# A change to a kernel

A Trainium2 kernel in Tile. Each change is traced through the code before it is run; then its result is given, and at the end why.

## The inputs

From the reference program:

~~~python
D_MODEL = 1024
BATCH = 1
SEQ = 256
DEPTH = 2
GLA_HEADS = 4
GLA_DK = 128
GLA_DV = 128
GLA_QK = GLA_HEADS * GLA_DK
GLA_V = GLA_HEADS * GLA_DV
GLA_GATE_RANK = 16
GLA_GATE_NORM = 16.0
GLA_CHUNK = 64
GMLP_GROUPS = 4
GMLP_GROUP_CH = 128
GMLP_WIDTH = GMLP_GROUPS * GMLP_GROUP_CH
GMLP_CHUNK = 128
MOBA_HEADS = 4
MOBA_HD = 128
MOBA_W = MOBA_HEADS * MOBA_HD
MOBA_BLOCK = 256
MOBA_TOPK = 3
MOBA_QBLOCK = 64
ROPE_THETA = 500000.0
ROPE_DIMS = MOBA_HD // 4
N_BRANCH = 3
BRANCH_W = 512
D_FF = 4 * D_MODEL
IN_COLS = 2 * GLA_QK + 2 * GLA_V + GLA_GATE_RANK + 2 * GMLP_WIDTH + 3 * MOBA_W + N_BRANCH * D_MODEL
DEEPNORM_ALPHA = (2 * DEPTH) ** 0.25
DEEPNORM_BETA = (8 * DEPTH) ** -0.25
LN_EPS = 1e-5
RMS_EPS = 1e-6
kernel_name = 'hybrid_gla_gmlp_moba_deepnorm'
_drawn_inputs = setup_inputs
def setup_inputs(seed: int = 0) -> dict:
    key = jax.random.key(seed)
    ks = jax.random.split(key, 20)
    L, D = DEPTH, D_MODEL
    nrm = lambda k, shape, s: jax.random.normal(k, shape, jnp.float32) * s
    offset = jax.random.randint(ks[1], (BATCH, 1), 0, 1024, dtype=jnp.int32)
    return {
        'x': nrm(ks[0], (BATCH, SEQ, D), 1.0),
        'positions': offset + jnp.arange(SEQ, dtype=jnp.int32)[None, :],
        'w_in': nrm(ks[2], (L, D, IN_COLS), D ** -0.5),
        'w_gate_up': nrm(ks[3], (L, GLA_GATE_RANK, GLA_QK), GLA_GATE_RANK ** -0.5),
        'b_gate': nrm(ks[4], (L, GLA_QK), 0.1),
        'gla_norm_w': 1.0 + nrm(ks[5], (L, GLA_DV), 0.02),
        'gmlp_ln_g': 1.0 + nrm(ks[6], (L, GMLP_WIDTH), 0.02),
        'gmlp_ln_b': nrm(ks[7], (L, GMLP_WIDTH), 0.02),
        'gmlp_w_s': nrm(ks[8], (L, GMLP_GROUPS, GMLP_CHUNK, GMLP_CHUNK), 0.5 * GMLP_CHUNK ** -0.5),
        'gmlp_b_s': 1.0 + nrm(ks[9], (L, GMLP_GROUPS, GMLP_CHUNK), 0.1),
        'w_branch': nrm(ks[10], (L, N_BRANCH, BRANCH_W, D), BRANCH_W ** -0.5),
        'w_out': nrm(ks[11], (L, D, D), DEEPNORM_BETA * D ** -0.5),
        'ln1_g': 1.0 + nrm(ks[12], (L, D), 0.02),
        'ln1_b': nrm(ks[13], (L, D), 0.02),
        'w_ff1': nrm(ks[14], (L, D, D_FF), D ** -0.5),
        'w_ff2': nrm(ks[15], (L, D_FF, D), DEEPNORM_BETA * D_FF ** -0.5),
        'ln2_g': 1.0 + nrm(ks[16], (L, D), 0.02),
        'ln2_b': nrm(ks[17], (L, D), 0.02),
    }
def setup_inputs(seed=0):
    import zlib
    import numpy as np
    out = dict(_drawn_inputs(seed))
    spreads = {}
    factors = {'w_gate_up': 3.166,
     'b_gate': 7.951,
     'gla_norm_w': 26.077,
     'gmlp_ln_g': 48.112,
     'gmlp_ln_b': 48.605,
     'gmlp_b_s': 3.113}
    for name, (base, spread) in spreads.items():
        noise = np.random.default_rng([zlib.crc32(name.encode()), seed]).standard_normal(out[name].shape)
        drawn = base * np.exp(spread * noise) if base else spread * noise
        out[name] = __import__('jax').numpy.asarray(drawn.astype(out[name].dtype))
    for name, factor in factors.items():
        out[name] = (out[name] * factor).astype(out[name].dtype)
    return out
~~~

## The kernel

This version passes the check below. Parts that the changes do not touch are left out, as marked.

~~~python
from contextlib import ExitStack
import numpy as np
import concourse.bass as bass
import concourse.tile as tile
from concourse import mybir
from concourse._compat import with_exitstack
F32 = mybir.dt.float32
F32R = mybir.dt.float32r
I32 = mybir.dt.int32
U8 = mybir.dt.uint8
AF = mybir.ActivationFunctionType
OP = mybir.AluOpType
AX = mybir.AxisListType
D = 1024
# ... lines 15 to 17 left out
NT = 2
H = 4
C_GQ, C_GK, C_GV, C_GG, C_LR, C_U, C_V, C_MQ, C_MK, C_MV, C_GL = (
    0, 512, 1024, 1536, 2048, 2064, 2576, 3088, 3600, 4112, 4624)
IN_COLS = 7696
ALPHA = (2 * L) ** 0.25
LN_EPS = 1e-5
RMS_EPS = 1e-6
SCALE = 128 ** -0.5
NEG = -3.0e38
# ... lines 28 to 34 stand in the diff
        self.first = self.last = None
class Unit:
    def __init__(self, pe, post, uses):
        self.pe, self.post, self.uses, self.start = pe, post, uses, None
@with_exitstack
def block_kernel(ctx, tc, ins, out):
    nc = tc.nc
    ctx.enter_context(tc.manual_schedule())
    sb = ctx.enter_context(tc.tile_pool(name="sb", bufs=1))
    psum = ctx.enter_context(tc.tile_pool(name="psum", bufs=1, space=bass.MemoryType.PSUM))
    def sbt(tag, width, name, bufs=1, dt=F32):
        return sb.tile([128, width], dt, tag=tag, name=name, bufs=bufs)
    def pbank(tag, name):
        return psum.tile([128, 512], F32, tag=tag, name=name, bufs=4)
    def v3(t, n):
        return t.rearrange("p (a b) -> p a b", a=n)
    x_in = ins["x"][0]
    xres = [sbt(f"xr{t}", D, f"xr{t}") for t in range(NT)]
    def load_x(t):
        for h in range(2):
            sl = slice(h * 512, (h + 1) * 512)
            nc.sync.dma_start(xres[t][:, sl], x_in[t * 128:(t + 1) * 128, sl])
    load_x(0)
    pieces = []
    units = []
    def piece(src, a, n):
        p = Piece(src, (a, n))
# ... lines 62 to 97 stand in the diff
        nc.gpsimd.memset(moba_mask[:, 128:256], 1)
        yield
        for h in range(H):
            nc.vector.tensor_scalar(gla_mask[:, h * 128:(h + 1) * 128], jp, 0.0, None, op0=OP.is_ge)
            nc.vector.memset(gla_mask[0:64, h * 128 + 64:(h + 1) * 128], 0)
        for c0 in (0, 256):
            nc.vector.tensor_scalar(moba_mask[:, c0:c0 + 128], jp, 0.0, None, op0=OP.is_le)
        yield
    def rope_tables():
        pos_i = sbt("PT", 384, "posi", bufs=2).bitcast(I32)[:32, :256]
        pos = ins["positions"]
        nc.sync.dma_start(pos_i, bass.AP(tensor=pos.tensor, offset=pos.offset, ap=[[0, 32], [1, 256]]))
        inv = sbt("inv", 1, "inv")
        nc.sync.dma_start(inv[:32], ins["rope_inv"])
        yield
        yield
        w = sbt("Rbl", 1024, "ropew")[:32].rearrange("p (a b) -> p a b", a=4)
        ang, kk, r = w[:, 0], w[:, 1], w[:, 2]
        nc.vector.tensor_copy(ang, pos_i)
        nc.vector.tensor_scalar(ang, ang, inv[:32], None, op0=OP.mult)
        TWO_PI = 2 * np.pi
        c1 = 6.28125
        rem = TWO_PI - c1
        c2 = float((np.array([rem], np.float32).view(np.uint32) & np.uint32(0xFFFFF000)).view(np.float32)[0])
        c3 = float(np.float32(rem - c2))
        magic = 12582912.0
        for tab, quarter in ((ctab, 0.25), (stab, 0.0)):
            nc.vector.tensor_scalar(kk, ang, float(np.float32(1.0 / TWO_PI)), quarter, op0=OP.mult, op1=OP.add)
            nc.vector.tensor_scalar(kk, kk, magic, None, op0=OP.add)
            nc.vector.tensor_scalar(kk, kk, magic, None, op0=OP.subtract)
            nc.vector.scalar_tensor_tensor(r, kk, -c1, ang, op0=OP.mult, op1=OP.add)
            nc.vector.scalar_tensor_tensor(r, kk, -c2, r, op0=OP.mult, op1=OP.add)
            nc.vector.scalar_tensor_tensor(r, kk, -c3, r, op0=OP.mult, op1=OP.add)
            if quarter:
                nc.vector.tensor_scalar(r, r, float(np.float32(np.pi / 2)), None, op0=OP.add)
            lim = 3.1415925
            nc.vector.tensor_scalar(r, r, lim, -lim, op0=OP.min, op1=OP.max)
            nc.scalar.activation(tab, r, AF.Sin)
            yield
        nc.vector.tensor_scalar(stab[0:16], stab[0:16], -1.0, None, op0=OP.mult)
# ... lines 138 to 140 left out
    def transpose_split(src, dst_hi, dst_lo, t, half):
        p = pbank("pw", "pT")
        for k in range(4):
            nc.tensor.transpose(p[:, k * 128:(k + 1) * 128], src[:, (half * 4 + k) * 128:(half * 4 + k + 1) * 128], ident)
        sl = (slice(None), slice(half * 4, half * 4 + 4), slice(t * 128, (t + 1) * 128))
        nc.scalar.copy(dst_hi[sl], v3(p, 4))
        nc.vector.tensor_tensor(dst_lo[sl], v3(p, 4), dst_hi[sl].bitcast(F32), op=OP.subtract)
    def residual_norm(t, acc, lnp, dst, final=False):
        g, b = lnp
        xr = xres[t]
        st = sbt("st", 12, "st", bufs=2)
        mv = sbt("mv", 3, "mvar", bufs=2)
        for h in range(2):
            sl = slice(h * 512, (h + 1) * 512)
# ... lines 155 to 160 left out
        for h in range(2):
            sl = slice(h * 512, (h + 1) * 512)
            nc.vector.scalar_tensor_tensor(xr[:, sl], xr[:, sl], mv[:, 0:1], g[:, sl], op0=OP.subtract, op1=OP.mult)
        for h in range(2):
            sl = slice(h * 512, (h + 1) * 512)
# ... lines 166 to 173 left out
        hi, lo = dst()
        for h in range(2):
            transpose_split(xr, hi, lo, t, h)
    def acc_w(o, p, x, cs, k0, start, stop):
        hi, lo = x
        n = p.shape[0]
        for i in range(n):
            k = k0 + i
            tr = [(p.hi[:, i, cs], hi[:, k, :]), (p.hi[:, i, cs], lo[:, k, :]), (p.lo[:, i, cs], hi[:, k, :])]
            for j, (w, a) in enumerate(tr):
                nc.tensor.matmul(o, w, a, start=start and i == 0 and j == 0, stop=stop and i == n - 1 and j == 2)
    def acc_s(o, b, i, x, k, t, cs, start, stop):
        hi, lo = x
        ts = slice(t * 128, (t + 1) * 128)
        tr = [(hi[:, k, ts], b.hi[:, i, cs]), (hi[:, k, ts], b.lo[:, i, cs]), (lo[:, k, ts], b.hi[:, i, cs])]
        for j, (a, w) in enumerate(tr):
            nc.tensor.matmul(o, a, w, start=start and j == 0, stop=stop and j == 2)
# ... lines 191 to 200 left out
    def build_layer(l, xT):
        w_in = ins["w_in"][l].rearrange("(k p) c -> p k c", p=128)
        st = {}
        def params_a():
            lng = sbt("Rke", 1024, "lng")
            for i, nm in enumerate(("gmlp_ln_g", "gmlp_ln_b")):
                a = ins[nm][l]
                nc.sync.dma_start(lng[:, i * 512:(i + 1) * 512],
                                    bass.AP(tensor=a.tensor, offset=a.offset, ap=[[0, 128], [1, 512]]))
            ws = sbt("RkT", 1024, "ws")
# ... lines 211 to 223 stand in the diff
                a = ins[f"ln{which}_{nm}"][l]
                t = sbt(tag, 1024, f"ln{nm}")
                nc.sync.dma_start(t, bass.AP(tensor=a.tensor, offset=a.offset, ap=[[0, 128], [1, 1024]]))
                r.append(t)
            return r
        def gmlp_v_post(t):
# ... lines 230 to 232 left out
            yield
            for _ in range(2 if t else 6):
                yield
            s6 = sbt("st", 12, "st", bufs=2)
            mv = sbt("mv", 3, "mvar", bufs=2)
            nc.vector.bn_stats(s6[:, 0:6], vs)
            nc.vector.bn_aggr(mv[:, 0:2], s6[:, 0:6])
            rstd_of(mv[:, 2:3], mv[:, 1:2], LN_EPS)
            nc.vector.scalar_tensor_tensor(vs, vs, mv[:, 0:1], st["lng"][:, 0:512], op0=OP.subtract, op1=OP.mult)
            yield
            nc.vector.scalar_tensor_tensor(vs, vs, mv[:, 2:3], st["lng"][:, 512:], op0=OP.mult, op1=OP.add)
        def gmlp_ws():
# ... lines 245 to 255 stand in the diff
            tmp = {}
            bh, bl = v3(sbt("Rbh", 1024, "bh").bitcast(F32R), 4), v3(sbt("Rbl", 1024, "bl").bitcast(F32R), 4)
            st["b"] = (bh, bl)
            for t in range(NT):
                p = pbank("ps", "pvs")
                for g in range(4):
                    sl = slice(g * 128, (g + 1) * 128)
                    nc.tensor.matmul(p[:, sl], v[:, t * 512 + g * 128:t * 512 + (g + 1) * 128], wst[:, sl],
                                     start=True, stop=True)
                tmp[t] = sbt("Rz" if t else "Rt", 1024, "vs")[:, :512]
                nc.vector.tensor_tensor(tmp[t], p, st["ws"][:, 512:], op=OP.add)
                yield
            for t in range(NT):
                ts = slice(t * 128, (t + 1) * 128)
                y = v3(tmp[t], 4)
                nc.vector.tensor_tensor(y, y, u[:, :, ts], op=OP.mult)
                nc.scalar.copy(bh[:, :, ts], y)
# ... lines 273 to 280 stand in the diff
            for i in range(2):
# ... lines 282 to 288 stand in the diff
                    nc.scalar.activation(e[:, h], pj, AF.Abs, bias=st["bg"][:, h:h + 1])
                    nc.vector.tensor_scalar(m[:, h], pj, st["bg"][:, h:h + 1], 0.0, op0=OP.add, op1=OP.min)
            yield
            ef, mf = e.rearrange("p a b -> p (a b)"), m.rearrange("p a b -> p (a b)")
            nc.scalar.activation(ef, ef, AF.Exp, scale=-1.0)
            nc.scalar.activation(ef, ef, AF.Ln, bias=1.0)
            yield
            nc.vector.tensor_tensor(mf, mf, ef, op=OP.subtract)
            bc = v3(sbt("Rke", 1024, "bcum"), 4)
            for h in range(H):
# ... lines 299 to 304 stand in the diff
            bc = st["bc"].rearrange("p a b -> p (a b)")
            q, k, v = st["gq"], st["gk"], st["gv"]
            e1 = sbt("Rt", 1024, "ep")
            nc.scalar.activation(e1, bc, AF.Exp, scale=1.0 / 16.0)
            yield
            nc.vector.scalar_tensor_tensor(q, q, SCALE, e1, op0=OP.mult, op1=OP.mult)
# ... lines 311 to 314 left out
            nc.vector.tensor_tensor(ke.rearrange("p (a b) -> p a b", b=64), b64[:, :, 63:64].to_broadcast([128, 16, 64]),
                                    b64, op=OP.subtract)
            yield
            nc.scalar.activation(ke, ke, AF.Exp, scale=1.0 / 16.0)
            nc.scalar.activation(bc, bc, AF.Exp, scale=-1.0 / 16.0)
            yield
            nc.vector.tensor_tensor(ke, ke, k, op=OP.mult)
# ... lines 322 to 333 left out
            q3, k3 = v3(q, 4), v3(k, 4)
            for t in range(NT):
                p = pbank("ps", "pat")
                ts = slice(t * 128, (t + 1) * 128)
# ... lines 338 to 340 left out
            yield
            sts = sbt("RS", 1536, "states")
            v4 = v.rearrange("p (t h d) -> p t h d", t=2, h=4)
            for n in range(3):
                t, rows = n // 2, slice((n % 2) * 64, (n % 2) * 64 + 64)
                p = pbank("ps", "pkv")
                for h in range(H):
                    nc.tensor.matmul(p[:, h * 128:(h + 1) * 128], kT4[rows, t, h, :], v4[rows, t, h, :], start=True, stop=True)
                cur = sts[:, n * 512:(n + 1) * 512]
                if n == 0:
                    nc.scalar.copy(cur, p)
                else:
                    for h in range(H):
                        sl = slice(h * 128, (h + 1) * 128)
                        nc.vector.scalar_tensor_tensor(cur[:, sl], sts[:, (n - 1) * 512 + h * 128:(n - 1) * 512 + (h + 1) * 128],
                                                       dec[:, h * 4 + n:h * 4 + n + 1], p[:, sl], op0=OP.mult, op1=OP.add)
# ... lines 357 to 401 stand in the diff
            x = st[nm].rearrange("p (a b) -> p a b", a=4)[:32]
            w = sbt("Rbl", 1024, "ropet")[:32]
            w3 = v3(w, 4)
            nc.vector.stream_shuffle(w, st[nm][:32], [(i + 16) % 32 for i in range(32)])
            nc.vector.tensor_tensor(w3, w3, stab[:, None, :].to_broadcast([32, 4, 256]), op=OP.mult)
            yield
            nc.vector.tensor_tensor(x, x, ctab[:, None, :].to_broadcast([32, 4, 256]), op=OP.mult)
            nc.vector.tensor_tensor(x, x, w3, op=OP.add)
            yield
        def moba_main():
            q3, k3 = v3(st["mq"], 4), v3(st["mk"], 4)
            v4 = st["mv"].rearrange("p (t h d) -> p t h d", t=2, h=4)
            hd = [dict() for _ in range(H)]
            def scores(h):
                p = pbank("ps", "psc")
                nc.tensor.matmul(p[:, 0:128], q3[:, h, 0:128], k3[:, h, 0:128], start=True, stop=True)
                nc.tensor.matmul(p[:, 128:384], q3[:, h, 128:256], k3[:, h, :], start=True, stop=True)
# ... lines 419 to 426 left out
            def expo(h):
                s, m = hd[h]["s"], hd[h]["m"]
                for t, sl in enumerate((slice(0, 128), slice(128, 384))):
                    nc.scalar.activation(s[:, sl], s[:, sl], AF.Exp, bias=m[:, 2 + t:3 + t], scale=SCALE,
                                         accum_out=m[:, 4 + t:5 + t])
# ... lines 432 to 442 left out
            def pv(h):
                pt = hd[h]["pt"]
                if h == 0:
                    assert "gla_done" in st
                    st["c"] = (v3(sbt("Rgv", 1024, "ch").bitcast(F32R), 4), v3(sbt("RkT", 1024, "cl").bitcast(F32R), 4))
                ch, cl = st["c"]
                p = pbank("ps", "ppv")
                nc.tensor.matmul(p[:, 0:128], v4[:, 0, h, :], pt[:, 0:128], start=True, stop=True)
                nc.tensor.matmul(p[:, 128:256], v4[:, 0, h, :], pt[:, 128:256], start=True, stop=False)
                nc.tensor.matmul(p[:, 128:256], v4[:, 1, h, :], pt[:, 256:384], start=False, stop=True)
                nc.scalar.copy(ch[:, h], p[:, 0:256])
                nc.vector.tensor_tensor(cl[:, h], p[:, 0:256], ch[:, h].bitcast(F32), op=OP.subtract)
            for i in range(H + 3):
                for f, d in ((pv, 3), (trans, 2), (scores, 0), (expo, 1)):
                    if 0 <= i - d < H:
                        f(i - d)
                if i - 1 == H - 1:
                    st["exps_done"] = True
                yield
                if i < H:
                    yield
# ... lines 464 to 474 stand in the diff
                        def pe(t=t, nm=nm, bb=bb, kh=kh):
                            if kh == 0:
                                st["ps_" + nm, t] = pbank("ps", "pS" + nm)
                            for k in range(kh * 4, kh * 4 + 4):
                                acc_s(st["ps_" + nm, t], bb[k // 2], k % 2, xT(), k, t, slice(0, 512), k == 0, k == 7)
                        add_unit(bb[kh * 2:kh * 2 + 2], pe, (lambda t=t, fin=fin: fin(t)) if kh else None)
        def fin_v(t):
# ... lines 482 to 485 left out
            side.append(g)
        def fin_copy(nm, tag):
            def fin(t):
                if t == 0:
                    st[nm] = sbt(tag, 1024, nm)
                nc.scalar.copy(st[nm][:, t * 512:(t + 1) * 512], st["ps_" + nm, t])
            return fin
        st["fin_v"] = fin_v
        st["fin_gv"] = fin_copy("gv", "Rgv")
        st["fin_mv"] = fin_copy("mv", "Rbh")
        def w_units(c0, ntile, post):
            for j in range(ntile // 2):
                bb = w_pieces(w_in, c0 + j * 256, 256)
                for kh in range(2):
                    def pe(b=bb[kh], j=j, kh=kh):
                        for i in range(2):
                            m = 2 * j + i
                            if kh == 0:
                                st["pw", c0, m] = pbank("pw", "pW")
                            acc_w(st["pw", c0, m][:, :256], b, xT(), slice(i * 128, (i + 1) * 128), kh * 4, kh == 0, kh == 1)
                    def po(j=j):
                        for i in range(2):
# ... lines 508 to 514 stand in the diff
                side.append(gmlp_ws())
            nc.scalar.activation(v3(st["u"], 4)[:, m], p, AF.Gelu)
# ... lines 517 to 529 stand in the diff
                    st["G"] = v3(sbt("G", 6144, "gates"), 24)
                G = st["G"]
                i = br * 8 + m
                if br == 1:
                    nc.scalar.activation(G[:, i], p, AF.Sigmoid)
                    return
                if "sig_from" not in st:
                    if st.get("exps_done"):
                        raw = sorted(st["raw"])
                        for a in raw:
                            nc.scalar.activation(G[:, a], G[:, a], AF.Sigmoid)
                        st["sig_from"] = True
                    else:
                        st.setdefault("raw", []).append(i)
                        nc.scalar.copy(G[:, i], p)
                        return
                nc.scalar.activation(G[:, i], p, AF.Sigmoid)
            return post
        w_units(C_GL + 1024, 8, post_gl(1))
        def branch_units(br, key, post):
            wb = ins["w_branch"][l][br].rearrange("(k p) c -> p k c", p=128)
            for j in range(4):
                b = w_pieces(wb, j * 256, 256, 4)[0]
                def pe(b=b, j=j):
                    for i in range(2):
                        st["pb", br, 2 * j + i] = pbank("pw", "pB")
                        acc_w(st["pb", br, 2 * j + i][:, :256], b, st[key], slice(i * 128, (i + 1) * 128), 0, True, True)
                def po(j=j):
                    for i in range(2):
                        post(2 * j + i, st["pb", br, 2 * j + i][:, :256])
                add_unit([b], pe, po)
        def post_bb(m, p):
# ... lines 562 to 573 stand in the diff
                    st[nm] = sbt(tag, 1024, nm)
                nc.scalar.copy(v3(st[nm], 4)[:, m], p)
# ... lines 576 to 581 stand in the diff
        w_units(C_MK, 4, post_copy("mk", "Rv", lambda: rope("mk")))
        s_units(["mv"], [C_MV])
        first_gl = len(units)
        w_units(C_GL, 8, post_gl(0))
        units[first_gl].start = lambda: side.append(moba_main())
        w_units(C_GL + 2048, 8, post_gl(2))
        def post_ba(m, p):
            G = st["G"]
            g = G[:, m]
            nc.vector.tensor_tensor(g, p, g, op=OP.mult)
            nc.gpsimd.tensor_tensor(G[:, 8 + m], G[:, 8 + m], g, op=OP.add)
        branch_units(0, "a", post_ba)
        mT = new_xT("X", 4096)
        def post_bc(m, p):
            G = st["G"]
            g = G[:, 16 + m]
            hi, lo = mT()
# ... lines 599 to 609 left out
        def out_units(bl, acc_of, x_of, start0, fin, j0=0):
# ... lines 611 to 615 left out
            def unit(t, js, hfs, post=None):
                def pe():
                    for j in js:
                        for hf in hfs:
                            mm(t, j, hf)
                add_unit([bl[j] for j in js], pe, post)
# ... lines 622 to 634 left out
        def fin_of(which, dst, final=False):
            def fin(t, hf):
                if hf == 0:
                    st["fin", t] = residual_norm(t, st["acc", which, t], st[f"ln{which}"], dst, final)
                next(st["fin", t])
                if hf == 1:
                    side.append(st["fin", t])
# ... lines 642 to 647 left out
        units[first_out].start = ln1_load
        wf1 = ins["w_ff1"][l].rearrange("(k p) c -> p k c", p=128)
        wf2 = ins["w_ff2"][l].rearrange("(k p) c -> p k c", p=128)
# ... lines 651 to 653 left out
        def new_h(j):
            t = sbt(htags[j % 5], 1024, "h").bitcast(F32R)
            st["h", j] = (v3(t[:, :512], 2), v3(t[:, 512:], 2))
        fb = [w_pieces(wf1, j * 256, 256) for j in range(NS)]
        for t in range(NT):
            for j in range(NS):
                def pe(j=j, t=t):
                    p = st["pf", j, t] = pbank("pw", "pF")
                    for k in range(8):
# ... lines 663 to 669 stand in the diff
                        yield
                        if t == 0:
                            new_h(j)
                        hi, lo = st["h", j]
                        p = pbank("pw", "pFT")
                        for i in range(2):
                            nc.tensor.transpose(p[:, i * 128:(i + 1) * 128], r[:, i * 128:(i + 1) * 128], ident)
                        ts = slice(t * 128, (t + 1) * 128)
                        pv = v3(p[:, :256], 2)
                        nc.scalar.copy(hi[:, :, ts], pv)
                        nc.vector.tensor_tensor(lo[:, :, ts], pv, hi[:, :, ts].bitcast(F32), op=OP.subtract)
                    g = tr()
                    next(g)
                    side.append(g)
                add_unit(fb[j], pe, post)
        def ff1_units(j):
            bb = w_pieces(wf1, j * 256, 256)
            for kh in range(2):
                def pe(b=bb[kh], kh=kh):
                    for i in range(2):
                        if kh == 0:
                            st["pf", j, i] = pbank("pw", "pF")
                        acc_w(st["pf", j, i][:, :256], b, x1T(), slice(i * 128, (i + 1) * 128), kh * 4, kh == 0, kh == 1)
                def post():
# ... lines 694 to 700 stand in the diff
                        nc.vector.tensor_tensor(lo[:, i], r, hi[:, i].bitcast(F32), op=OP.subtract)
                add_unit([bb[kh]], pe, post if kh else None)
        def ff2_units(j):
            bb = [piece(wf2[:, 2 * j + i:2 * j + i + 1, :], 1, 1024) for i in range(2)]
            for i in range(2):
                def pe(i=i):
                    for t in range(NT):
                        acc = acc_of(2)(t)
                        for hf in range(2):
                            acc_s(acc[hf], bb[i], 0, st["h", j], i, t, slice(hf * 512, (hf + 1) * 512), j == 0 and i == 0, False)
                add_unit([bb[i]], pe)
        first_ff = len(units)
# ... lines 713 to 717 left out
        units[first_ff].start = ln2_load
        xN = new_xT("X", 4096)
        b2 = [piece(wf2[:, k:k + 1, :], 1, 1024) for k in range(2 * (NF - NS), 2 * NF)]
        first_b2 = len(units)
        out_units(b2, acc_of(2), lambda j: (st["h", NF - NS + j // 2], j % 2), False, fin_of(2, xN, l == L - 1))
# ... lines 723 to 740 stand in the diff
            if p.first is None:
                p.first = i
            p.last = i
    assert all(a.first <= b.first for a, b in zip(pieces, pieces[1:]))
    hi_at, lo_at = {}, {}
# ... lines 746 to 752 stand in the diff
        prev = s
        hi_at.setdefault(max(s, -1), []).append(p)
        lo_at.setdefault(max(min(s + 1, p.first), s, -1), []).append(p)
    loaded = [0]
    def load_upto(n):
        while loaded[0] < min(n, len(pieces)):
            start_load(pieces[loaded[0]])
            loaded[0] += 1
    taken = [0]
    rank = {id(p): n for n, p in enumerate(pieces)}
    def take_lo():
        split_lo(pieces[taken[0]])
        taken[0] += 1
        load_upto(taken[0] + RAW_BUFS)
    def splits(i):
        for p in hi_at.get(i, []):
            while taken[0] <= rank[id(p)] - RAW_BUFS:
# ... lines 770 to 772 left out
            while taken[0] <= rank[id(p)]:
                take_lo()
    def advance():
        for g in list(side):
            try:
# ... lines 778 to 789 stand in the diff
        advance()
        splits(i)
        u.pe()
        if u.post:
            u.post()
    while side:
        advance()
_INS = ['x', 'positions', 'w_in', 'w_gate_up', 'b_gate', 'gla_norm_w', 'gmlp_ln_g', 'gmlp_ln_b', 'gmlp_w_s', 'gmlp_b_s',
# ... lines 798 to 816 left out
~~~

## The check

Each version is built for the chip and then run in the instruction-level simulator with its race detector on. The run must end, and the outputs must be finite and agree with the reference within bounds. A version can fail by a data race, a semaphore race, a deadlock, NaN or inf, wrong values, a read of memory that it has not written, or a refusal by the build. The simulator fills memory that was never written with NaN and refuses most reads of bytes that still belong to an earlier tile. Tile gives a tile its slot at its first write; tiles of one tag take their slots in the order in which the code first writes them, while other ready work may be reordered; a deadlock over slots is found when the kernel is built. The race detector takes semaphore waits and drains, with what follows from them, as order. Queue order serves between TensorE's matmuls and transposes, except in the row-tile case below; on another engine it does not order a compute instruction's write after an earlier compute instruction's read, whatever the distance. It also counts as data races, when nothing orders them, two engines on one PSUM bank and 32-partition quadrant, reads included; two matmuls from different row tiles of one tiling mode into one bank and quadrant; and two Pool instructions in which different Q7 cores both read or both write the same 16 partitions, the cores being counted from each operand's start partition. A wait on an engine's compute instruction covers its earlier compute instructions. Most reads of SBUF or PSUM bytes last written under another tensor's name are refused, padding included.

## Change 1, to the kernel above

~~~diff
--- before.py
+++ after.py
@@ -28,7 +28,7 @@
 RAW_BUFS = 4
 SPLIT_BUFS = 9
 LEAD = 7
-WARM = 8
+WARM = 10
 class Piece:
     def __init__(self, src, shape):
         self.src, self.shape = src, shape
@@ -62,36 +62,43 @@
         pieces.append(p)
         return p
     def start_load(p):
-        p.raw = v3(sbt("wraw", 1024, "wraw", bufs=RAW_BUFS), p.shape[0])
+        n = p.shape[0] * p.shape[1]
+        p.raw = v3(sbt("wraw", 1024, "wraw", bufs=RAW_BUFS)[:, :n], p.shape[0])
         nc.sync.dma_start(p.raw, p.src)
     def split_hi(p):
-        p.hi = v3(sb.tile([128, 1024], F32R, tag="whi", name="whi", bufs=SPLIT_BUFS), p.shape[0])
+        n = p.shape[0] * p.shape[1]
+        p.hi = v3(sb.tile([128, 1024], F32R, tag="whi", name="whi", bufs=SPLIT_BUFS)[:, :n], p.shape[0])
         nc.scalar.copy(p.hi, p.raw)
     def split_lo(p):
-        p.lo = v3(sb.tile([128, 1024], F32R, tag="wlo", name="wlo", bufs=SPLIT_BUFS), p.shape[0])
+        n = p.shape[0] * p.shape[1]
+        p.lo = v3(sb.tile([128, 1024], F32R, tag="wlo", name="wlo", bufs=SPLIT_BUFS)[:, :n], p.shape[0])
         nc.vector.tensor_tensor(p.lo, p.raw, p.hi.bitcast(F32), op=OP.subtract)
     def add_unit(uses, pe, post=None):
         units.append(Unit(pe, post, uses))
     side = []
     jp = sb.tile([128, 128], I32, tag="jp", name="jp")
     nc.gpsimd.iota(jp, pattern=[[1, 128]], base=0, channel_multiplier=-1)
+    wtile = sbt("PT", 384, "warmt", bufs=2)[:, :128]
+    nc.vector.memset(wtile, 0.0)
+    warm = psum.tile([128, 512], F32, tag="pw", name="warm", bufs=4)
+    for _ in range(WARM):
+        nc.tensor.matmul(warm[:, :128], wtile, wtile, start=True, stop=True)
     ident = sbt("ident", 128, "ident")
     nc.vector.tensor_scalar(ident, jp, 0.0, None, op0=OP.is_equal)
     tril_t = sbt("trilt", 128, "trilt")
     nc.vector.tensor_scalar(tril_t, jp, 0.0, None, op0=OP.is_ge)
-    warm = psum.tile([128, 512], F32, tag="pw", name="warm", bufs=4)
-    for _ in range(WARM):
-        nc.tensor.matmul(warm[:, :128], ident, ident, start=True, stop=True)
     half_c = sbt("halfc", 1, "halfc")
     nc.gpsimd.memset(half_c, -0.5)
-    mean_c = sbt("meanc", 1, "meanc")
-    nc.gpsimd.memset(mean_c, 1.0 / 128.0)
+    wgx = sb.tile([80, 512], F32R, tag="wgx", name="wgx")
+    lrx = sb.tile([80, 256], F32R, tag="lrx", name="lrx")
     gla_mask = sb.tile([128, 512], U8, tag="glam", name="glam")
     moba_mask = sb.tile([128, 384], U8, tag="mobam", name="mobam")
     scan_mask = sbt("scanm", 256, "scanm")
     ctab = sb.tile([32, 256], F32, tag="ctab", name="ctab")
     stab = sb.tile([32, 256], F32, tag="stab", name="stab")
     def late_consts():
+        nc.gpsimd.memset(wgx.bitcast(F32), 0.0)
+        nc.gpsimd.memset(lrx.bitcast(F32), 0.0)
         nc.gpsimd.memset(scan_mask, 1.0)
         for n in range(4):
             nc.gpsimd.memset(scan_mask[:, n * 64:n * 64 + 1], 0.0)
@@ -211,13 +218,16 @@
             nc.sync.dma_start(v3(ws[:, :512], 4), ins["gmlp_w_s"][l].rearrange("g t s -> t g s"))
             a = ins["gmlp_b_s"][l]
             nc.sync.dma_start(ws[:, 512:], bass.AP(tensor=a.tensor, offset=a.offset, ap=[[0, 128], [1, 512]]))
-            wg = sb.tile([16, 512], F32, tag="wg", name="wg")
-            nc.sync.dma_start(wg, ins["w_gate_up"][l])
+            rs = sbt("RS", 1536, "wst")
+            wst, wg, st["wgtmp"] = rs[:, :512], rs[:, 512:1024], rs[:, 1024:]
+            for r in (0, 32, 64):
+                nc.sync.dma_start(wg[r:r + 16], ins["w_gate_up"][l])
             bg = sbt("bg", 4, "bg")
             nc.sync.dma_start(bg, ins["b_gate"][l].rearrange("(h p) -> p h", p=128))
-            nw = sbt("nw", 1, "nw")
-            nc.sync.dma_start(nw, ins["gla_norm_w"][l].rearrange("(p o) -> p o", o=1))
-            st.update(lng=lng, ws=ws, wg=wg, bg=bg, nw=nw)
+            nw = sbt("nw", 128, "nw")
+            a = ins["gla_norm_w"][l]
+            nc.sync.dma_start(nw, bass.AP(tensor=a.tensor, offset=a.offset, ap=[[0, 128], [1, 128]]))
+            st.update(lng=lng, ws=ws, wst=wst, wgraw=wg, bg=bg, nw=nw)
         def params_ln(which):
             r = []
             for nm, tag in (("g", "Rt"), ("b", "Rz")):
@@ -245,11 +255,11 @@
             p = pbank("pw", "pws")
             for g in range(4):
                 nc.tensor.transpose(p[:, g * 128:(g + 1) * 128], st["ws"][:, g * 128:(g + 1) * 128], ident)
-            wst = sbt("RS", 1536, "wst")
+            wst = st["wst"]
             for g in range(4):
                 sl = slice(g * 128, (g + 1) * 128)
                 nc.vector.tensor_tensor(wst[:, sl], p[:, sl], tril_t, op=OP.mult)
-            st["wst"] = wst
+            st["wst_done"] = True
             yield
         def gmlp_main():
             u, v, wst = v3(st["u"], 4), st["v"], st["wst"]
@@ -273,8 +283,8 @@
                 nc.vector.tensor_tensor(bl[:, :, ts], y, bh[:, :, ts].bitcast(F32), op=OP.subtract)
                 yield
         def gla_gate():
-            lr = sbt("PT", 384, "lr", bufs=2)[:16, :256]
-            nc.scalar.copy(lr, st["ps_lr"][:16, :256])
+            for _ in range(2 if l else 5):
+                yield
             nc.scalar.preload_act_table_set("natural_log_exp_and_others")
             yield
             e, m = v3(sbt("Rt", 1024, "gla_e"), 4), v3(sbt("Rz", 1024, "gla_z"), 4)
@@ -282,7 +292,7 @@
                 p = pbank("ps", "pg")
                 for j in range(2):
                     h = 2 * i + j
-                    nc.tensor.matmul(p[:, j * 256:(j + 1) * 256], st["wg"][:, h * 128:(h + 1) * 128], lr, start=True, stop=True)
+                    nc.tensor.matmul(p[:, j * 256:(j + 1) * 256], wgx[:, h * 128:(h + 1) * 128], lrx, start=True, stop=True)
                 for j in range(2):
                     h = 2 * i + j
                     pj = p[:, j * 256:(j + 1) * 256]
@@ -299,6 +309,7 @@
                 nc.vector.tensor_tensor_scan(bc[:, h], scan_mask, m[:, h], 0.0, op0=OP.mult, op1=OP.add)
             st["bc"] = bc
             yield
+        st["gla_gate"] = gla_gate
         def gla_main():
             while "bc" not in st:
                 yield
@@ -357,45 +368,42 @@
                 yield
             o, sq = sbt("Rz", 1024, "o"), sbt("Rt", 1024, "osq")
             at4 = at.rearrange("p (t h d) -> p t h d", t=2, h=4)
-            for i in range(2):
+            rs = sbt("rs", 8, "rs")
+            for t in range(NT):
                 p = pbank("ps", "po")
-                for j in range(2):
-                    h = 2 * i + j
-                    for t in range(NT):
-                        c0 = j * 256 + t * 128
-                        nc.tensor.matmul(p[:, c0:c0 + 128], v4[:, t, h, :], at4[:, t, h, :], start=True, stop=False)
-                        for n in range(2 * t, 2 * t + 2):
-                            if n == 0:
-                                continue
-                            off = j * 256 + n * 64
-                            nc.tensor.matmul(p[:, off:off + 64], sts[:, (n - 1) * 512 + h * 128:(n - 1) * 512 + (h + 1) * 128],
-                                             q3[:, h, n * 64:(n + 1) * 64], start=False, stop=n == 2 * t + 1)
-                sl = slice(i * 512, (i + 1) * 512)
-                nc.scalar.copy(o[:, sl], p)
-                nc.scalar.activation(sq[:, sl], p, AF.Square)
-                yield
-            p = pbank("ps", "pms")
-            for h in range(H):
-                for t in range(NT):
-                    i = h * 2 + t
-                    nc.tensor.matmul(p[:, i:i + 1], sq[:, h * 256 + t * 128:h * 256 + (t + 1) * 128], mean_c, start=True, stop=True)
-            rs = sbt("rs", 8, "rs")
-            nc.vector.tensor_scalar(rs, p[:, 0:8], RMS_EPS, None, op0=OP.add)
+                for h in range(H):
+                    c = slice(h * 128, (h + 1) * 128)
+                    nc.tensor.matmul(p[:, c], at4[:, t, h, :], v4[:, t, h, :], start=True, stop=False)
+                    for n in range(max(2 * t, 1), 2 * t + 2):
+                        nc.tensor.matmul(p[(n % 2) * 64:(n % 2) * 64 + 64, c], q3[:, h, n * 64:(n + 1) * 64],
+                                         sts[:, (n - 1) * 512 + h * 128:(n - 1) * 512 + (h + 1) * 128],
+                                         start=False, stop=n == 2 * t + 1)
+                nc.scalar.copy(o[:, t * 512:(t + 1) * 512], p)
+                yield
+                for h in range(H):
+                    c = slice(t * 512 + h * 128, t * 512 + (h + 1) * 128)
+                    nc.scalar.activation(sq[:, c], o[:, c], AF.Square, accum_out=rs[:, t * 4 + h:t * 4 + h + 1])
+            nc.vector.tensor_scalar(rs, rs, 1.0 / 128.0, RMS_EPS, op0=OP.mult, op1=OP.add)
             nc.gpsimd.tensor_tensor(rs, rs, half_c.to_broadcast([128, 8]), op=OP.pow)
             yield
             yield
-            for i in range(2):
-                p = pbank("ps", "prs")
-                for j in range(4):
-                    nc.tensor.transpose(p[:, j * 128:(j + 1) * 128], rs[:, i * 4 + j:i * 4 + j + 1].to_broadcast([128, 128]), ident)
-                sl = slice(i * 512, (i + 1) * 512)
-                nc.vector.scalar_tensor_tensor(o[:, sl], o[:, sl], st["nw"], p, op0=OP.mult, op1=OP.mult)
-            yield
-            nc.vector.tensor_tensor(o, o, st["gg"], op=OP.mult)
+            for i in range(8):
+                c = slice(i * 128, (i + 1) * 128)
+                nc.vector.scalar_tensor_tensor(o[:, c], o[:, c], rs[:, i:i + 1], st["gg"][:, c], op0=OP.mult, op1=OP.mult)
+                if i == 3:
+                    yield
+            yield
             ah, al = sbt("Rq", 1024, "ah").bitcast(F32R), sbt("Rk", 1024, "al").bitcast(F32R)
-            nc.scalar.copy(ah, o)
-            nc.vector.tensor_tensor(al, o, ah.bitcast(F32), op=OP.subtract)
             st["a"] = (v3(ah, 4), v3(al, 4))
+            for t in range(NT):
+                p = pbank("ps", "poT")
+                for h in range(H):
+                    c = slice(h * 128, (h + 1) * 128)
+                    nc.tensor.transpose(p[:, c], o[:, t * 512 + h * 128:t * 512 + (h + 1) * 128], ident)
+                ts = slice(t * 128, (t + 1) * 128)
+                nc.scalar.copy(st["a"][0][:, :, ts], v3(p, 4))
+                nc.vector.tensor_tensor(st["a"][1][:, :, ts], v3(p, 4), st["a"][0][:, :, ts].bitcast(F32), op=OP.subtract)
+                yield
             st["gla_done"] = True
             yield
         def rope(nm):
@@ -464,11 +472,40 @@
         def w_pieces(w, c0, c, kt=8, step=4):
             return [piece(w[:, k:k + step, c0:c0 + c], step, c) for k in range(0, kt, step)]
         st["params"] = params_a
+        def first_units():
+            sizes = [1, 1, 1, 1, 2, 2]
+            bb, k0 = [], 0
+            for a in sizes:
+                bb.append((k0, piece(w_in[:, k0:k0 + a, C_V:C_V + 512], a, 512)))
+                k0 += a
+            k0 = 0
+            gv = []
+            for a in (2, 2, 2, 2):
+                gv.append((k0, piece(w_in[:, k0:k0 + a, C_GV:C_GV + 512], a, 512)))
+                k0 += a
+            def unit(nm, part, t):
+                fin = st["fin_" + nm]
+                def pe():
+                    for k, p in part:
+                        if k == 0:
+                            st["ps_" + nm, t] = pbank("ps", "pS" + nm)
+                        for i in range(p.shape[0]):
+                            acc_s(st["ps_" + nm, t], p, i, xT(), k + i, t, slice(0, 512), k + i == 0, k + i == 7)
+                last = part[-1][0] + part[-1][1].shape[0] == 8
+                add_unit([p for _, p in part], pe, (lambda: fin(t)) if last else None)
+            for part in (bb[0:2], bb[2:4]):
+                unit("v", part, 0)
+            for part in (bb[0:2], bb[2:4]):
+                unit("v", part, 1)
+            for p in bb[4:]:
+                for t in range(NT):
+                    unit("v", [p], t)
+            for p in gv:
+                for t in range(NT):
+                    unit("gv", [p], t)
         def s_units(names, cols):
             bl = [w_pieces(w_in, c, 512, 8, 2) for c in cols]
             seq = [(t, i, kh) for t in range(NT) for i in range(len(names)) for kh in range(2)]
-            if l == 0:
-                seq.sort(key=lambda s: (s[1], s[2], s[0]))
             for t, i, kh in seq:
                         nm, bb = names[i], bl[i]
                         fin = st["fin_" + nm]
@@ -508,7 +545,10 @@
                             m = 2 * j + i
                             post(m, st["pw", c0, m][:, :256])
                     add_unit([bb[kh]], pe, po if kh else None)
-        s_units(["v", "gv"], [C_V, C_GV])
+        if l == 0:
+            first_units()
+        else:
+            s_units(["v", "gv"], [C_V, C_GV])
         def post_u(m, p):
             if m == 0:
                 st["u"] = sbt("Ru", 1024, "u")
@@ -517,13 +557,49 @@
             if m == 3:
                 side.append(gmlp_main())
         w_units(C_U, 4, post_u)
-        def post_gg(m, p):
-            if m == 0:
+        def gg_units():
+            def start():
                 st["gg"] = sbt("Rgg", 1024, "gg")
-            g = v3(st["gg"], 4)[:, m]
-            nc.scalar.activation(g, p, AF.Sigmoid)
-            nc.vector.tensor_tensor(g, p, g, op=OP.mult)
-        w_units(C_GG, 4, post_gg)
+                st["pgg"] = [[pbank("ps", "pGG") for _ in range(2)] for _ in range(NT)]
+            for k in range(8):
+                p = piece(w_in[:, k:k + 1, C_GG:C_GG + 528], 1, 528)
+                def pe(k=k, p=p):
+                    if k == 0:
+                        start()
+                    for t in range(NT):
+                        for j in range(2):
+                            acc_s(st["pgg"][t][j][:, :264], p, 0, xT(), k, t, slice(j * 264, j * 264 + 264), k == 0, k == 7)
+                add_unit([p], pe, post_gg if k == 7 else None)
+        def post_gg():
+            lrs = sbt("lrs", 32, "lrs")
+            for t in range(NT):
+                for j, n in ((0, 264), (1, 248)):
+                    g = st["gg"][:, t * 512 + j * 264:t * 512 + j * 264 + n]
+                    p = st["pgg"][t][j]
+                    nc.scalar.activation(g, p[:, :n], AF.Sigmoid)
+                    nc.vector.tensor_tensor(g, p[:, :n], g, op=OP.mult)
+                nc.vector.tensor_copy(lrs[:, t * 16:(t + 1) * 16], st["pgg"][t][1][:, 248:264])
+            st["lrs"] = lrs
+            def weigh():
+                yield
+                g8 = v3(st["gg"], 8)
+                nc.gpsimd.tensor_tensor(g8, g8, st["nw"][:, None, :].to_broadcast([128, 8, 128]), op=OP.mult)
+                yield
+                raw = st["wgraw"]
+                tmp = st["wgtmp"].bitcast(F32R)
+                nc.scalar.copy(wgx[0:16], raw[0:16])
+                nc.scalar.copy(wgx[32:48], raw[32:48])
+                nc.scalar.copy(tmp[64:80], raw[64:80])
+                yield
+                nc.vector.tensor_tensor(wgx[64:80], raw[64:80], tmp[64:80].bitcast(F32), op=OP.subtract)
+                p = pbank("pw", "plr")
+                for t in range(NT):
+                    nc.tensor.transpose(p[:16, t * 128:(t + 1) * 128], lrs[:, t * 16:(t + 1) * 16], ident)
+                nc.scalar.copy(lrx[0:16], p[:16, :256])
+                nc.scalar.copy(lrx[64:80], p[:16, :256])
+                nc.vector.tensor_tensor(lrx[32:48], p[:16, :256], lrx[0:16].bitcast(F32), op=OP.subtract)
+            side.append(weigh())
+        gg_units()
         def post_gl(br):
             def post(m, p):
                 if "G" not in st:
@@ -562,12 +638,6 @@
             g = st["G"][:, 8 + m]
             nc.vector.tensor_tensor(g, p, g, op=OP.mult)
         branch_units(1, "b", post_bb)
-        blr = piece(w_in[:, :, C_LR:C_LR + 128], 8, 128)
-        def pe_lr():
-            st["ps_lr"] = pbank("pw", "pLR")
-            acc_w(st["ps_lr"][:, :256], blr, xT(), slice(0, 128), 0, True, True)
-        st["lr_unit"] = len(units)
-        add_unit([blr], pe_lr, lambda: side.append(gla_gate()))
         def post_copy(nm, tag, then=None):
             def post(m, p):
                 if m == 0:
@@ -576,6 +646,7 @@
                 if m == 3 and then:
                     side.append(then())
             return post
+        st["gk_unit"] = len(units)
         w_units(C_GK, 4, post_copy("gk", "Rk"))
         w_units(C_GQ, 4, post_copy("gq", "Rq", gla_main))
         w_units(C_MQ, 4, post_copy("mq", "Ru", lambda: rope("mq")))
@@ -663,7 +734,7 @@
                         acc_s(p[:, :256], fb[j][k // 4], k % 4, x1T(), k, t, slice(0, 256), k == 0, k == 7)
                 def post(j=j, t=t):
                     def tr():
-                        r = sbt("fr", 256, "fr", bufs=3)
+                        r = sbt("SP" if j % 2 else "PT", 384, "fr", bufs=2)[:, :256]
                         nc.scalar.activation(r, st["pf", j, t][:, :256], AF.Relu)
                         nc.scalar.activation(r, r, AF.Square)
                         yield
@@ -694,7 +765,7 @@
                     new_h(j)
                     hi, lo = st["h", j]
                     for i in range(2):
-                        r = sbt("fr", 256, "fr", bufs=3)
+                        r = sbt("SP" if j % 2 else "PT", 384, "fr", bufs=2)[:, :256]
                         nc.scalar.activation(r, st["pf", j, i][:, :256], AF.Relu)
                         nc.scalar.activation(hi[:, i], r, AF.Square)
                         nc.vector.tensor_tensor(r, r, r, op=OP.mult)
@@ -723,18 +794,18 @@
         st["late_unit"] = first_b2
         return xN, st
     x0T = new_xT("X", 4096)
-    def initial(t):
+    def initial(t, h):
         hi, lo = x0T()
-        for h in range(2):
-            transpose_split(xres[t], hi, lo, t, h)
+        transpose_split(xres[t], hi, lo, t, h)
     xT = x0T
     sts = []
     for l in range(L):
         xT, s = build_layer(l, xT)
         sts.append(s)
-    units[2].start = sts[0]["params"]
-    units[6].start = lambda: side.append(late_consts())
-    units[sts[0]["lr_unit"]].start = lambda: side.append(rope_tables())
+    units[4].start = sts[0]["params"]
+    units[8].start = lambda: side.append(late_consts())
+    units[sts[0]["gk_unit"]].start = lambda: (side.append(rope_tables()), side.append(sts[0]["gla_gate"]()))
+    units[sts[1]["gk_unit"]].start = lambda: side.append(sts[1]["gla_gate"]())
     units[sts[0]["late_unit"]].start = sts[1]["params"]
     for i, u in enumerate(units):
         for p in u.uses:
@@ -746,7 +817,7 @@
     prev, count, extra = -LEAD, 0, 0
     for n, p in enumerate(pieces):
         free = max(q.last for q in pieces[:n - SPLIT_BUFS + 1]) + 1 if n >= SPLIT_BUFS else -LEAD
-        s = max(prev + 1, free, p.first - LEAD)
+        s = max(prev + 1, free, p.first - (LEAD if n > 8 else 3))
         if count < 2 and max(prev, free) == prev and (p.first - s < 3 or p.first - s < LEAD - 1 and prev >= extra + 2):
             s = extra = prev
         count = count + 1 if s == prev else 1
@@ -778,12 +849,12 @@
                 next(g)
             except StopIteration:
                 side.remove(g)
-    load_upto(2)
+    load_upto(RAW_BUFS)
     load_x(1)
-    load_upto(RAW_BUFS)
-    initial(0)
+    initial(0, 0)
     splits(-1)
-    units[1].start = lambda: initial(1)
+    units[1].start = lambda: (initial(0, 1), initial(1, 0))
+    units[2].start = lambda: initial(1, 1)
     for i, u in enumerate(units):
         if u.start:
             u.start()
~~~

### Trace

1. Hunks in order.
- WARM goes 8→10, and the warm matmuls read a zeroed `PT` slice.
- `start_load`, `split_hi` and `split_lo` slice tiles to `n` columns.
- `wgx` [80,512] and `lrx` [80,256] in F32R are new, zeroed in `late_consts`; `mean_c` goes.
- `params_a`: one `RS` tile holds wst, the raw gate weight and tmp; `nw` becomes a 128-wide broadcast.
- `gmlp_ws` uses `st["wst"]`.
- `gla_gate` yields 5 or 2 times first and runs one K=80 matmul per head.
- `gla_main` output is token-major, with 64-row PSUM outputs, `accum_out` sums and final transposes through `ps`.
- `first_units` is new for layer 0; the `s_units` sort goes.
- `gg_units` takes four `ps` banks over eight units and includes the 16 LR columns. `weigh` is new; the LR unit goes.
- `fr` moves to tags `SP`/`PT`.
- Start hooks, initial transposes and the lead formula change.

2. Warm-up. `nc.vector.memset(wtile, 0.0)` writes columns 0:128 before the matmuls read the same view. The bank is still tag `pw`, first in order. The next `PT` tiles follow in the ring. Closed by the memset.

3. Piece views. The largest new piece is 1×528 and `[:, :n]` fits in 1024. Old pieces give n=1024. The DMA, the copy and the subtract all cover the same n columns, so no padding is read.

4. First units, layer 0. `sizes = [1,1,1,1,2,2]` gives k0 = 0,1,2,3,4,6. Units are: 0 = k0-1 t0, 1 = k2-3 t0, 2 = k0-1 t1, 3 = k2-3 t1, 4/5 = k4-5, 6/7 = k6-7, then gv at 8..15. Is xT present in time? `initial(0, 0)` writes k0-3 t0 before unit 0. Unit 1's start writes k4-7 t0 and k0-3 t1. Unit 2's start writes k4-7 t1. Unit 4 is the first reader of k4. Every read is covered. `start` is true only at k+i==0 and `stop` only at 7, which is right.

5. Split schedule. n=0: s = max(-6,-7,-3) = -3. n=1: s=-2, pulled back to -3. n=2: -2. n=3: -1, pulled back to -2. All four land at hi_at[-1]. n=4 (first 4): 1. n=5 (first 6): 3. n=6: 5, n=7: 7, n=8: 9. n=9: free = 2+1 = 3 and s=10, pulled back to 9. Each s is no later than its first use. `load_upto(RAW_BUFS)` supplies the four raw tiles, and each `take_lo` loads one more. Firsts are monotone, as the assert asks.

6. Gate operands. `wgx` rows 0:16 and 32:48 hold hi and 64:80 lo; `lrx` rows 0:16 hold hi, 32:48 lo, 64:80 hi. The sum is hi·hi + hi·lo + lo·hi, the same three terms as elsewhere. The gap rows are zero from `late_consts`, started at unit 8, well before `weigh`. Raw rows 64:80 come from the DMA loop over `(0, 32, 64)`, and tmp rows 64:80 are written by the copy before the subtract. The two SBUF inputs of each subtract start in one quadrant. The F32 view of the zeroing memset on F32R tiles is a slight builder question; the Trainium skill does not say.

7. GLA output. For t=0, n=1 the output is `p[64:128, c]` with q columns 64:128, and for t=1, n=2,3 it is rows 0:64 then 64:128. Does a later head's `start=True` break an earlier head? The skill page "PSUM — Partial Sum Buffer" says such a matmul clears written-bits over the whole bank in the quadrants it writes, data intact. Head h finishes both its corrections before head h+1 starts, so nothing of h accumulates afterwards. Row tiles are all K=128. `rs` column t*4+h matches `i` over 128-column blocks of `o` (t*512+h*128), and gg has the same layout. The transposes return it to (h, token), the old form.

8. gg columns. 512+16 = 528 = 2×264. For j=1 the gg part is 248 wide, and LR is 248:264. Each bank holds 264 fp32 values, within 512. `lrs` columns t*16 are both written. Values are right.

9. gg banks against other users of tag `ps`. `pbank` has `bufs=4`. `start()` at k=0 makes `[[pbank("ps", "pGG") for _ in range(2)] for _ in range(NT)]`, which is 2×2 = 4 tiles. All four get their first write in the k=0 unit, and their readers stand only in `post_gg` after k=7. So from k=0 through k=7 all four slots are taken. Does anything else first-write a `ps` tile in that span?

10. The last `post_u` call (m=3) runs `side.append(gmlp_main())`, and `gg_units()` follows `w_units(C_U, 4, post_u)` directly. The main loop runs `advance()` before `u.pe()`.
- Unit gg k=0: `advance()` runs `gmlp_main` to its first yield: `p = pbank("ps", "pvs")` for t=0, four matmuls, the add, `yield`. Then pe takes the four pGG tiles, the last of them able to use pvs0's slot after the add reads it.
- Unit gg k=1: `advance()` resumes the loop at t=1. `pbank("ps", "pvs")` is a fifth tile, and its matmuls are coded before the k=1 gg matmuls.
No yield comes before the loop or between the trips except the one per t; the printed lines of `gmlp_main` are continuous here.

11. Can pvs1 get a slot? It needs one pGG tile released. The earliest release follows `post_gg`'s Sigmoid and multiply, which need the k=7 matmuls. Under `ctx.enter_context(tc.manual_schedule())` the TensorE stream follows the code, so matmuls k=1..7 sit behind the pvs1 matmul on the same queue. pvs1 waits for a release that waits for k=7, and k=7 stands behind pvs1. That is a closed cycle. Only a scheduler that lifted k=1..7 over the blocked matmul would escape it; that is the one doubt. The old gg went through `w_units` and `pw`, two tiles per pair of units, so no such hold existed there.

12. Layer 1 has the same pattern, since `gg_units()` and `post_u` do not depend on l. `weigh` uses `pw` and does not matter here. `gla_gate` starts only at `gk_unit`, after pGG is released.

13. `fr` on `SP`/`PT`. r is first written in `next(g)` and read at the next `advance()`, so at most two per tag are live. MoBA's tiles are finished by then. `RS`: the states tile in `gla_main` comes after wst and raw are last read. Layer 1's tile comes at the late unit, after the states. The definition of `SP` in `scores` is left out.

14. Weighing. The arithmetic, the coverage of new tiles and the piece schedule hold. The fault met first is the fifth `ps` tile at gg k=1 while four pGG accumulators hold every slot. It would be found when the kernel is built, as a slot deadlock. The forecast is a deadlock.

Verdict before the run: it deadlocks (chance of passing: 21 in 100).

### Result

The version deadlocked.

~~~text
DeadlockException: Deadlock detected!
Tile pvs_550 (needed by I-551, InstMatmult from kernel.py::273) is waiting for a slot of tag 'ps' of pool 'psum' (bufs=4); all of that tag's slots are held by pGG_534, pGG_535, pGG_536, pGG_537.
Tile wraw_561 (needed by I-562, InstDMACopy from kernel.py::67) is waiting for a slot of tag 'wraw' (without tag= or offset=, a tile's tag is its name) of pool 'sb' (bufs=4); all of that tag's slots are held by wraw_416, wraw_458, wraw_490, wraw_531.
If the tiles on a line above must be live at the same time, raise bufs= for their tag or give some of them another tag.
  line 884, in kernel: with tile.TileContext(nc) as tc:
~~~

## Trying a fix

Steps 9 to 11 of the trace found this fault: `pvs_550` is the fifth `ps` tile, and `pGG_534` to `pGG_537` hold all four slots. `wraw_561` likely waits only behind the same stall. The repair must take `pvs` from a tag that the accumulators do not fill.

~~~diff
--- before.py
+++ after.py
@@ -268,5 +268,5 @@
             st["b"] = (bh, bl)
             for t in range(NT):
-                p = pbank("ps", "pvs")
+                p = pbank("pw", "pvs")
                 for g in range(4):
                     sl = slice(g * 128, (g + 1) * 128)
~~~

Both `pvs` tiles now use `pw`, whose earlier `pW` tiles for u are released by Gelu reads coded before them. The gg units open no `pw` tile, and `plr` comes after them. The two tags keep four banks each, so PSUM does not grow. A fault hidden until now may remain in the new gate operands, the 64-row outputs or the yield count before `gla_done`, part of which rests on left-out lines. Passing is likelier than not. Chance of passing: 76 in 100.

The patched version stopped with an error in the simulator.

~~~text
RuntimeError: I-1772: start=True matmul into po_1769 clears the has_written bits of its PSUM bank on partitions 0-127 while an accumulation group is still open there (no stop=True yet): that group's next start=False matmul would overwrite its partial sums instead of accumulating
~~~

### A second try, on top of the first

The run got past the slot deadlock, so the first fault is gone, and one that it hid now shows. In tile `po_1769` at t=0, head 0 opens all 128 rows with `start=True, stop=False`. Its only correction, n=1, carries the stop on rows 64:128. Rows 0:64 get no stop, and head 1's start, by the order of the code I-1772, clears the bits of a group still open there. At t=1 the n=2 matmul also leaves rows 0:64 open, since only n=3 stops. Step 7 judged later accumulation, not the missing stop. Each 64-row half needs its own start and stop, complete before the next head; for n=0 one matmul is the whole group. The printed gg and v accumulators hold one group per bank and need no such change.

~~~diff
--- before.py
+++ after.py
@@ -374,9 +374,11 @@
                 for h in range(H):
                     c = slice(h * 128, (h + 1) * 128)
-                    nc.tensor.matmul(p[:, c], at4[:, t, h, :], v4[:, t, h, :], start=True, stop=False)
-                    for n in range(max(2 * t, 1), 2 * t + 2):
-                        nc.tensor.matmul(p[(n % 2) * 64:(n % 2) * 64 + 64, c], q3[:, h, n * 64:(n + 1) * 64],
-                                         sts[:, (n - 1) * 512 + h * 128:(n - 1) * 512 + (h + 1) * 128],
-                                         start=False, stop=n == 2 * t + 1)
+                    for n in range(2 * t, 2 * t + 2):
+                        rows = slice((n % 2) * 64, (n % 2) * 64 + 64)
+                        nc.tensor.matmul(p[rows, c], at4[:, t, h, rows], v4[:, t, h, :], start=True, stop=n == 0)
+                        if n:
+                            nc.tensor.matmul(p[rows, c], q3[:, h, n * 64:(n + 1) * 64],
+                                             sts[:, (n - 1) * 512 + h * 128:(n - 1) * 512 + (h + 1) * 128],
+                                             start=False, stop=True)
                 nc.scalar.copy(o[:, t * 512:(t + 1) * 512], p)
                 yield
~~~

Each half now opens and closes on its own 64 rows before the next start touches those quadrants, and every element keeps the same terms in the same order. All operands still contract over 128 partitions, so no second row tile arises. Each bank takes four more matmuls and no new tile. What comes later in the run, the `accum_out` sums, the final transposes, the `gla_done` order and layer 1, has not yet been simulated to its end, but passing is likely. Chance of passing: 80 in 100.

The patched version passed the check.

The run confirms that both patches together pass; it does not test the first hunk alone to the end, nor was the patched version run on a chip. The last patch only quiets the check, at four more matmuls per bank. The Trainium skill's page "PSUM — Partial Sum Buffer" states that the stop flag has no observable effect on hardware and that a start clears bits, not data. With the first patch alone no matmul of a head follows the next head's start, so by that page the missing stop would change no value; the last patch keeps the same terms in the same order. "must take `pvs` from a tag" is too strong: starting `gmlp_main` after the gg units would also break this cycle, though that was not run. So is "needs its own start and stop": at t=1 one closing 128-row matmul could serve both halves.

## Why change 1 failed

For the first fault the deciding rule stands in the message: a tile waits while all slots of its tag are held. Before the change `pbank("ps", "pvs")` was safe because gg ran through `w_units` on `pw`.

For the second, the check refuses a `start=True` matmul that clears bits of its PSUM bank in partitions where a group is still open in that bank; the rule stands in that message. In the old GLA output each matmul wrote all 128 partitions, so the last one, with its stop, covered all the rows that the start had opened.

On a chip. The build stops while the instructions are being ordered, so no program exists and nothing reaches a chip.

The trace in hindsight. The forecast was right, by the right cause; steps 9 to 11 decided it.

Step 3 is false in "The largest new piece is 1×528": `first_units` also makes pieces of 2×512 = 1024 columns, which fill the tile exactly and still fit. Step 5 is false in two counts. For n=5, "3" should be 1: 6−3 = 3 < 6 and prev 1 ≥ −2+2 pull it back. For n=7, "7" should be 5: 10−7 = 3 < 6 and prev 5 ≥ 1+2. None of these touches the deadlock.

Step 6 is false in "The two SBUF inputs of each subtract": the `lrx` subtract reads PSUM `p` and one SBUF operand. Its doubt about the F32 view is settled by the patched version, which keeps those memsets.

Step 7 is right that nothing of head h accumulates after head h+1 starts, but "both its corrections" is false at t=0, which has one, and the step missed that rows 0:64 get no stop. The check refuses that once the deadlock is gone.

Step 11's doubt, whether later matmuls could be lifted over `pvs`, is settled: they were not. Step 13 is false in "read at the next `advance()`": `tr` yields twice after it writes `r`, so the transposes read `r` at the second one; at most two per tag are still live. Its claim that MoBA's tiles are finished rested partly on left-out lines.

To carry over. When a change keeps as many accumulators of one PSUM tag open across several units as the tag has slots, list every unit run and every side generator stepped in that span and check that none first-writes another tile of that tag ahead of the closing matmul. When it splits an output by rows, check that every row opened by a start also gets a stop before the next start there, as this check asks; for the values, what counts is that no `start=False` matmul of the earlier group comes after that start.
